# A change to a kernel

A Trainium2 kernel in raw Bass. Each change is traced through the code before it is run; then its result is given, and at the end why.

## The inputs

From the reference program:

~~~python
D_MODEL = 1024
BATCH = 1
SEQ = 512
DEPTH = 1
CTX_LEN = 256
GRID_W = 64
HEAD_DIM = 128
N_Q_HEADS = D_MODEL // HEAD_DIM
N_KV_HEADS = N_Q_HEADS // 4
GQA_GROUP = N_Q_HEADS // N_KV_HEADS
ROPE_AXIS_DIM = HEAD_DIM // 2
ROPE_THETA = 10000.0
Q_BLOCK = 128
CONV_DIM = D_MODEL
CONV_WIDTH = 31
PEER_HEADS = 8
PEER_N_KEYS = 128
PEER_EXPERTS = PEER_N_KEYS * PEER_N_KEYS
PEER_TOPK = 16
PEER_KEY_DIM = 256
PEER_HALF = PEER_KEY_DIM // 2
PEER_CHUNK = 128
N_MOD = 6
EPS = 1e-6
Q_W = N_Q_HEADS * HEAD_DIM
KV_W = N_KV_HEADS * HEAD_DIM
IN_SPLITS = (Q_W, Q_W + KV_W, Q_W + 2 * KV_W, Q_W + 2 * KV_W + 2 * CONV_DIM, Q_W + 2 * KV_W + 2 * CONV_DIM + D_MODEL)
IN_W = IN_SPLITS[-1] + D_MODEL
N_MIXERS = 4
HEAD_DIM_2 = 64
N_Q_HEADS_2 = D_MODEL // HEAD_DIM_2
N_KV_HEADS_2 = 4
GQA_GROUP_2 = N_Q_HEADS_2 // N_KV_HEADS_2
ATTN_Q_DIM = N_Q_HEADS_2 * HEAD_DIM_2
ATTN_KV_DIM = N_KV_HEADS_2 * HEAD_DIM_2
ATTN_IN_DIM = ATTN_Q_DIM + 2 * ATTN_KV_DIM
SWA_WINDOW = 128
def setup_inputs(seed=0):
    out = dict(first_inputs(seed))
    for name, value in second_inputs(seed + 1).items():
        if name != "x":
            out[name + "_2"] = value
    return out
def setup_inputs(seed=0):
    import zlib
    import numpy as np
    out = dict(_drawn_inputs(seed))
    spreads = {}
    factors = {'ctx': 4.949,
     'b_mod': 3.969,
     'norm1_g': 2.966,
     'q_norm_g': 8.0,
     'k_norm_g': 8.0,
     'conv_b': 8.0,
     'conv_ln_g': 3.062,
     'conv_ln_b': 8.0,
     'norm_mix_2': 5.83,
     'norm_ffn_2': 4.054,
     'swa_sinks_2': 30.808}
    for name, (base, spread) in spreads.items():
        noise = np.random.default_rng([zlib.crc32(name.encode()), seed]).standard_normal(out[name].shape)
        drawn = base * np.exp(spread * noise) if base else spread * noise
        out[name] = __import__('jax').numpy.asarray(drawn.astype(out[name].dtype))
    for name, factor in factors.items():
        out[name] = (out[name] * factor).astype(out[name].dtype)
    return out
~~~

## The kernel

This version passes the check below. Parts that the changes do not touch are left out, as marked.

~~~python
from contextlib import ExitStack
import concourse.bass as bass
from concourse import mybir
F32 = mybir.dt.float32
F32R = mybir.dt.float32r
BF16 = mybir.dt.bfloat16
U32 = mybir.dt.uint32
ACT = mybir.ActivationFunctionType
ALU = mybir.AluOpType
AX = mybir.AxisListType
P = 128
D = 1024
KT = D // P
T = 512
TT = T // P
CTX = 256
S1 = T + CTX
ST = S1 // P
NH, NKV = 8, 2
TAPS = 31
PAD = TAPS // 2
GW = T + 2 * PAD
# ... lines 23 to 25 left out
NK = 128
NH2, NKV2, HD2 = 16, 4, 64
FF = 2816
# ... lines 29 to 36 stand in the diff
AO = Q + NH
CO = AO + 2 * KT
WO = CO + 2 * KT
WQ = WO + KT
EU = WQ + HP
# ... lines 42 to 44 left out
GU = SO + KT
DN = GU + 2 * FT
PANELS = DN + FT
# ... lines 48 to 54 stand in the diff
_at = 0
for _name, _n in (("b_mod", MOD_N), ("norm1", KT), ("norm2", KT), ("final1", KT), ("conv_w", KT * TAPS),
                  ("conv_b", KT), ("ln_g", KT), ("ln_b", KT), ("q_g", 1), ("k_g", 1), ("mix", KT), ("ffn", KT),
                  ("final2", KT), ("c", 2 * KT), ("sinks", NH2), ("slopes", NH2), ("ident", P), ("ones", P),
                  ("perm", P), ("iota", P), ("zero", 1)):
    SMALL[_name] = (_at, _n)
    _at += _n
SMALL_N = _at
ARENA = 20736
A_G = 0
A_CONV = A_G + KT * GW
A_K = A_CONV + KT * T
A_V = A_K + NKV * S1
A_Q = A_V + ST * 2 * P
# ... lines 69 to 75 stand in the diff
A_ROT = A_QN + 2 * T
A_VF = A_ROT + 2 * T
# ... lines 78 to 83 stand in the diff
A_STAGE = (0, 8192)
A_V1 = 8192
A_I1 = A_V1 + 64 * TOPK
# ... lines 87 to 95 left out
assert A_KEYS + HP * P <= 16384 and A_BF + T // 2 <= ARENA
A_WR, A_GR, A_Z = 0, 4 * T, 8 * T
A_Q2 = 0
A_K2 = A_Q2 + 8 * T
# ... lines 100 to 106 stand in the diff
        def sb(name, shape, dt=F32):
            return ctx.enter_context(nc.sbuf_tensor(name, shape, dt))
        def sem(name):
            return ctx.enter_context(nc.semaphore(name))
        x = sb("x", [P, KT, T])
        raw = sb("raw", [P, RAW, D])
        whi = sb("whi", [P, SPLIT, D], F32R)
        wlo = sb("wlo", [P, SPLIT, D], F32R)
# ... lines 115 to 118 left out
        sm = sb("sm", [P, SMALL_N])
        mod = sb("mod", [P, MOD_N, 2])
        gs1 = sb("gs1", [P, KT])
        gs1c = sb("gs1c", [P, KT])
        gs2 = sb("gs2", [P, KT])
        c_act = sb("c_act", [P, KT, 2])
        iota_b = sb("iota_b", [P, P], BF16)
        tiny = sb("tiny", [P, 64])
        sq = sb("sq", [P, 2, T])
        rstd = sb("rstd", [P, T])
        nt = sb("nt", [P, 2, T])
        ar = sb("ar", [P, ARENA])
        ps = ctx.enter_context(nc.psum_tensor("ps", [P, 8, T], F32))
        def area(at, *dims):
            n = 1
            for d in dims:
                n *= d
            v = ar[:, at:at + n]
            if len(dims) == 2:
                v = v.rearrange("p (a b) -> p a b", a=dims[0])
            elif len(dims) == 3:
                v = v.rearrange("p (a b c) -> p a b c", a=dims[0], b=dims[1])
            return v
        def col(name, i=0, n=1):
            at = SMALL[name][0] + i
            return sm[:, at:at + n]
        ident, ones, perm = col("ident", 0, P), col("ones", 0, P), col("perm", 0, P)
        f32 = lambda ap: ap.bitcast(F32)
        landed = [sem(f"landed{i}") for i in range(RAW)]
        hi_ready = sem("hi_ready")
        lo_ready = sem("lo_ready")
        used = sem("used")
# ... lines 151 to 158 stand in the diff
        x_ready = sem("x_ready")
# ... lines 160 to 165 stand in the diff
        qs_ready, sc_ready, top_ready, mx_ready, p_ready, rs_ready, pn_ready, pt_ready, pt_done, pv_ready, ohi_ready, o_ready = (
            sem(n) for n in ("qs_ready", "sc_ready", "top_ready", "mx_ready", "p_ready", "rs_ready", "pn_ready", "pt_ready",
                             "pt_done", "pv_ready", "ohi_ready", "o_ready"))
        cv_sum, cv_mu, cv_xc, cv_sq, cv_used, cv_var, cv_rt, cv_rstd, cv_t, cv_act, cv_hi, cv_ready = (
            sem(n) for n in ("cv_sum", "cv_mu", "cv_xc", "cv_sq", "cv_used", "cv_var", "cv_rt", "cv_rstd", "cv_t",
                             "cv_act", "cv_hi", "cv_ready"))
        co_mul = sem("co_mul")
        mhi_ready, m_ready = sem("mhi_ready"), sem("m_ready")
        qk_ready, s_ready, s_done = sem("qk_ready"), sem("s_ready"), sem("s_done")
        lv1, lv2, soft, soft_d, soft_e, ijw_t, ijw = (sem(n) for n in ("lv1", "lv2", "soft", "soft_d", "soft_e", "ijw_t", "ijw"))
        hot_ready, w_ready, w_staged = (sem(n) for n in ("hot_ready", "w_ready", "w_staged"))
        w_out = [sem(f"w_out{i}") for i in range(2)]
        ge_out = [sem(f"ge_out{i}") for i in range(4)]
        wg_in = [sem(f"wg_in{i}") for i in range(4)]
        z_ready, zhi_ready, zlo_ready, y_done = (sem(n) for n in ("z_ready", "zhi_ready", "zlo_ready", "y_done"))
        v2_feat, v2_turned, v2_done = sem("v2_feat"), sem("v2_turned"), sem("v2_done")
        sc2, bias2, mx2, nmx2, e2, snk2, den2, rec2, pn2, pt2, ptc2, pv2, ohi2, o2 = (
            sem(n) for n in ("sc2", "bias2", "mx2", "nmx2", "e2", "snk2", "den2", "rec2", "pn2", "pt2", "ptc2",
                             "pv2", "ohi2", "o2"))
        act_done, dhi_ready, dlo_ready, y2_done, out_done = (
            sem(n) for n in ("act_done", "dhi_ready", "dlo_ready", "y2_done", "out_done"))
        g_pad = area(A_G, KT, GW)
        conv = area(A_CONV, KT, T)
        kT = area(A_K, NKV, S1)
        v_tok = area(A_V, ST, 2 * P)
        qT = area(A_Q, NH, T)
        v_feat = area(A_VF, NKV, S1)
        q_slot = nt
# ... lines 194 to 199 stand in the diff
        prob = area(A_P, 2, S1)
        probT = area(A_PT, 2, ST, P)
        merged = area(A_M, KT, T)
# ... lines 203 to 212 left out
        hot = [v[:, :, :].rearrange("p a b -> p (a b)").bitcast(BF16).rearrange("p (t k n) -> p t k n", t=4, k=4)
               for v in (sq, nt)]
        tok_w = [q_key[:, 0, :], q_key[:, 1, :], rstd[:, :]]
        w_bf = area(A_BF, T // 2).bitcast(BF16)
        q2 = area(A_Q2, 8, T)
        k2 = area(A_K2, 2, T)
# ... lines 219 to 232 stand in the diff
            sp.dma_start(sm[:, :], small).then_inc(small_in, 16)
            def load(g, u):
                sp.dma_start(raw[:, u, :], panels[g]).then_inc(landed[u], 16)
            def load_dyn(i, g0, u):
                sp.wait_ge(lo_ready, i * 4 + (g0 + u - RAW + 1 - U))
                send(i, g0, u)
# ... lines 239 to 283 stand in the diff
            sp.dma_start(keys, keys_d).then_inc(keys_in, 16)
            with sp.Fori(1, (EV - WQ) // 4) as i:
                for u in range(4):
                    load_dyn(i, WQ, u)
            def load_wg(i, u):
                sp.dma_start(w_ring[:, u, :], w_d[bass.ds(i * 4 + u, 1)].rearrange("a p n -> (a p) n")).then_inc(wg_in[u], 16)
                sp.dma_start(ge_ring[:, u, :], ge_d[bass.ds(i * 4 + u, 1)].rearrange("a p n -> (a p) n")).then_inc(wg_in[u], 16)
            for done in w_out:
                sp.wait_ge(done, 16 * 4)
            for u in range(4):
                sp.wait_ge(ge_out[u], 16)
# ... lines 295 to 297 left out
            for done in ge_out:
                sp.wait_ge(done, 16 * (NK // 4))
# ... lines 300 to 315 left out
        def _(pe):
            def panel(g, u, bank, hi, lo, free, ready=None):
# ... lines 318 to 327 left out
                last.then_inc(used, 1)
            def strips(first, count, hi, lo, after=None, ready=None):
# ... lines 330 to 337 left out
                if count > 4:
                    with pe.Fori(1, count // 4) as i:
                        four(i)
            def norm_stats(n, src_width=T):
                for k in range(KT):
# ... lines 343 to 363 stand in the diff
                w_l = wlo[:, wu % SPLIT, k * P:(k + 1) * P]
                pe.matmul(bank, w_h, hi, start=first, stop=False)
                pe.matmul(bank, w_h, lo, start=False, stop=False)
                return pe.matmul(bank, w_l, hi, start=False, stop=last)
            def head_stats(n, slot, width=T):
                pe.wait_ge(ksq, n + 1)
                if not isinstance(n, int) or n:
                    pe.wait_ge(krt, n)
                pe.matmul(ps[:, 4, 0:width], ones, sq[:, slot, 0:width], start=True, stop=True).then_inc(kstat, 1)
            def head_rot(m, slot, normed):
# ... lines 374 to 376 left out
                pe.matmul(ps[:, 5, :], perm, q_n[:, slot, :], start=True, stop=True).then_inc(krot, 1)
            def kv_panel(u):
                g = KV + u
                pe.wait_ge(lo_ready, g + (1 - U))
                pe.wait_ge(bank_free, r_of(g) + 1)
# ... lines 382 to 422 left out
            pe.wait_ge(bank_free, r_of(AO) + 4)
            def att_scores(i, s):
                hu, t = s // TT % 2, s % TT
                b = 2 * (t % 2)
                if t == 0:
                    pe.wait_ge(qs_ready, i * 2 + (s // TT + 1))
                pe.matmul(ps[:, b, :], q_slot[:, hu, t * P:(t + 1) * P], kT[:, hu, 0:T], start=True, stop=True)
                pe.matmul(ps[:, b + 1, 0:CTX], q_slot[:, hu, t * P:(t + 1) * P], kT[:, hu, T:S1], start=True,
                          stop=True).then_inc(sc_ready, 1)
# ... lines 432 to 444 stand in the diff
                last.then_inc(pt_ready, 1)
                if ahead:
                    att_scores(i, s + 2)
                pe.wait_ge(pt_done, n + 1)
                if t == 0:
                    pe.wait_ge(o_ready, i * 2 + (hu + 1))
# ... lines 451 to 458 left out
            with pe.Fori(1, NH // 2 - 1) as i:
                for s in range(2 * TT):
                    att_step(i, s)
            for s in range(2 * TT):
                att_step(NH // 2 - 1, s, s + 2 < 2 * TT)
            pe.wait_ge(o_ready, NH + 2)
            with pe.Fori(0, 2 * KT // 4) as i:
# ... lines 466 to 472 stand in the diff
            last.then_inc(cv_sum, 1)
            for k in range(KT):
                pe.wait_ge(cv_sq, k + 1)
                pe.matmul(ps[:, 5, :], ones, sq[:, k % 2, :], start=(k == 0), stop=(k == KT - 1)).then_inc(cv_used, 1)
            pe.wait_ge(cv_ready, KT)
            with pe.Fori(0, 2 * KT // 4) as i:
# ... lines 479 to 484 stand in the diff
            def key_scores(i, u):
                for v in ((u - 1,) if 0 < u < 4 else (3,) if u == 4 else ()):
                    pe.wait_ge(qk_ready, i * 4 + (v + 1))
                    if not isinstance(i, int) or i:
                        pe.wait_ge(s_done, i * 4 + (v - 3))
                    for t in range(TT):
                        last = pe.matmul(ps[:, 4 + v, t * P:(t + 1) * P], q_key[:, v % 2, t * P:(t + 1) * P],
                                         keys[:, bass.ds(i * 4 + v, 1), :], start=True, stop=True)
# ... lines 493 to 496 left out
            for a in range(3):
                src = ij[:, a, :] if a < 2 else best.rearrange("p a b -> p (a b)")
# ... lines 499 to 549 left out
            pe.wait_ge(bank_free, r_of(SO) + 4)
            pe.wait_ge(v2_done, 2)
            groups = [(b, kt, half) for b in range(TT) for kt in range(2) for half in range(2)]
            def swa_scores(n):
                b, kt, half = groups[n]
                rows_ = slice(half * HD2, (half + 1) * HD2)
                if n >= 2:
                    pe.wait_ge(bias2, 4 * (n - 1))
                for r in range(4):
                    dst = ps[:, 2 * (n % 2) + r // 2, (r % 2) * 256 + (P if b == 0 else 0):(r % 2) * 256 + 256]
                    last = pe.matmul(dst, q2[rows_, kt * 4 + r, b * P:(b + 1) * P],
                                     k2[rows_, kt, max(b - 1, 0) * P:(b + 1) * P], start=True, stop=True)
                last.then_inc(sc2, 1)
            def swa_turn(n):
                b, kt, half = groups[n]
                tiles = (1,) if b == 0 else (0, 1)
                pe.wait_ge(pn2, n + 1)
                if n:
# ... lines 568 to 574 stand in the diff
                tiles = (1,) if b == 0 else (0, 1)
                pe.wait_ge(ptc2, n + 1)
                if n >= 2:
                    pe.wait_ge(o2, n - 1)
                rows_ = slice(half * HD2, (half + 1) * HD2)
                kv = 2 * kt + half
                for s in tiles:
# ... lines 582 to 593 stand in the diff
            norm_stats(5)
            strips(GU, 2 * FT, a_hi, a_lo, ready=(h_ready, 4 * KT))
            pe.wait_ge(bank_free, r_of(DN) + 4)
# ... lines 597 to 607 left out
        def _(act):
            def hi(g, u, i=None):
                act.wait_ge(landed[u % RAW], (g // 4 + rounds(g)) * 16 if i is None else i)
# ... lines 611 to 806 left out
            norm_sq(4, x)
            norm_hi(3, a_hi, lambda k: col("zero"))
# ... lines 809 to 823 stand in the diff
                if b == 0:
                    act.activation(p2T[:, 1, :], ps[:, 5, :], ACT.Copy).then_inc(ptc2, 1)
                else:
                    act.activation(p2T[:, :, :], ps[:, 4:6, :], ACT.Copy).then_inc(ptc2, 1)
            def swa_hi(n):
                b, kt, half = groups[n]
# ... lines 830 to 870 left out
        def _(dve):
# ... lines 872 to 876 left out
            def done(i, first, u):
                dve.wait_ge(used, i * 4 + (first + u + 1))
            def step(i, first, u):
                lo_next(i, first, u)
                dve.wait_ge(used, i * 4 + (first + u + 1))
            def norm_rstd(n, r=rstd[:, :]):
                dve.wait_ge(rt_ready, n + 1)
                dve.reciprocal(r, r).then_inc(rstd_ready, 1)
                dve.wait_ge(rstd_ready, n + 1)
            def norm_apply(m, src, gain, shift, hi_, lo_, width=T, r=rstd[:, :]):
                def low(k):
                    dve.wait_ge(nhi_ready, m * KT + k + 1)
                    dve.scalar_tensor_tensor(lo_[:, k, 0:width], nt[:, k % 2, 0:width], shift(k), f32(hi_[:, k, 0:width]),
                                             ALU.add, ALU.subtract).then_inc(h_ready, 1)
                for k in range(KT):
# ... lines 892 to 895 left out
                        dve.wait_ge(h_ready, m * KT)
                    dve.scalar_tensor_tensor(nt[:, k % 2, 0:width], src[:, k, 0:width], gain(k), r,
# ... lines 898 to 909 stand in the diff
            dve.wait_ge(used, U)
# ... lines 911 to 943 stand in the diff
                dve.wait_ge(krstd, n + 1)
                dve.scalar_tensor_tensor(dst, src, gain, rstd[:, 0:width], ALU.mult, ALU.mult).then_inc(kn, 1)
                dve.wait_ge(kn, n + 1)
            def head_turn(m, slot, dst):
                dve.tensor_tensor(q_rot[:, 0, :], q_n[:, slot, :], cos, ALU.mult).then_inc(kcos, 1)
                dve.wait_ge(krot, m + 1)
                dve.tensor_tensor(q_rot[:, 1, :], ps[:, 5, :], sin, ALU.mult).then_inc(ksin, 1)
                dve.wait_ge(kcos, m + 1)
                dve.wait_ge(ksin, m + 1)
                dve.tensor_tensor(dst, q_rot[:, 0, :], q_rot[:, 1, :], ALU.add).then_inc(k_done, 1)
# ... lines 954 to 956 left out
            dve.sem_inc(bank_free, 1)
# ... lines 958 to 985 left out
            def att_max(i, s):
# ... lines 987 to 989 left out
                dve.tensor_reduce(tiny[:, 4 + t:5 + t], ps[:, 2 * (t % 2):2 * (t % 2) + 2, :].rearrange("p a b -> p (a b)")[:, 0:S1],
                                  AX.X, ALU.max).then_inc(top_ready, 1)
                dve.wait_ge(top_ready, n + 1)
                dve.tensor_scalar(tiny[:, t:t + 1], tiny[:, 4 + t:5 + t], -(P ** -0.5), None, ALU.mult).then_inc(mx_ready, 1)
            def att_lo(m, h, hu):
                dve.wait_ge(ohi_ready, m + 1)
                at = bass.ds(h, 1) if not isinstance(h, int) else slice(h, h + 1)
                dve.tensor_tensor(b_lo[:, at, :], ps[:, 6 + hu, :].unsqueeze(1), f32(b_hi[:, at, :]), ALU.subtract).then_inc(o_ready, 1)
            def att_step(i, s, ahead=True, more=True):
# ... lines 999 to 1001 left out
                dve.reciprocal(tiny[:, 12 + t:13 + t], tiny[:, 8 + t:9 + t]).then_inc(rs_ready, 1)
                dve.wait_ge(rs_ready, n + 1)
                dve.tensor_scalar(prob[:, t % 2, :], prob[:, t % 2, :], tiny[:, 12 + t:13 + t], None, ALU.mult).then_inc(pn_ready, 1)
                if t == 0 and hu == 0:
                    att_queries(i + NH // 2, 1)
                elif t == 0 and more:
# ... lines 1008 to 1013 stand in the diff
                    att_lo(i * 2 - 1, i + (NH // 2 - 1), 1)
            att_queries(0, 0)
            att_max(0, 0)
            att_max(0, 1)
            for s in range(2 * TT):
                att_step(0, s)
            with dve.Fori(1, NH // 2 - 1) as i:
                for s in range(2 * TT):
                    att_step(i, s)
# ... lines 1023 to 1041 stand in the diff
            for k in range(KT):
                dve.tensor_tensor(conv[:, k, :], conv[:, k, :], nt[:, 0, :], ALU.subtract).then_inc(cv_xc, 1)
            dve.wait_ge(cv_rt, 1)
            dve.reciprocal(rstd[:, :], rstd[:, :]).then_inc(cv_rstd, 1)
            dve.wait_ge(cv_rstd, 1)
            dve.wait_ge(cv_xc, KT)
            for k in range(KT + 1):
                if k < KT:
                    if k >= 2:
                        dve.wait_ge(cv_act, k - 1)
                    dve.tensor_tensor(nt[:, k % 2, :], conv[:, k, :], rstd[:, :], ALU.mult).then_inc(cv_t, 1)
                if k:
                    dve.wait_ge(cv_hi, k)
# ... lines 1055 to 1060 stand in the diff
                        dve.wait_ge(gate_ready, p + (2 * KT + 1))
                        dve.tensor_tensor(nt[:, u // 2, :], sq[:, u // 2, :], ps[:, u, :], ALU.mult).then_inc(co_mul, 1)
# ... lines 1063 to 1068 stand in the diff
            def add_to_x(first, count, gain, ready0, arrived):
                with dve.Fori(0, count // 4) as i:
                    for u in range(4):
                        arrived(i, first, u)
                        n = i * 4 + u
                        xn = x[:, bass.ds(n, 1), :]
                        if gain is None:
                            dve.tensor_tensor(xn, ps[:, u, :], xn, ALU.add).then_inc(x_ready, 1)
                        else:
                            dve.scalar_tensor_tensor(xn, ps[:, u, :], mod[:, bass.ds(n + gain, 1), 0], xn, ALU.mult, ALU.add).then_inc(x_ready, 1)
                        dve.wait_ge(x_ready, n + (ready0 + 1))
                        dve.sem_inc(bank_free, 1)
# ... lines 1081 to 1138 left out
            at = lambda c, o: A + c * words + o
# ... lines 1140 to 1201 left out
            def one_hot(n, v):
                for t in range(4):
                    at = bass.ds(n * 4 + t, 1) if not isinstance(n, int) else slice(n * 4 + t, n * 4 + t + 1)
# ... lines 1205 to 1215 left out
            def weigh(i, u):
                n = i * 4 + u
                slot, times = u % 4, u // 4
# ... lines 1219 to 1251 left out
            for u in range(2):
                dve.wait_ge(used, SW + u + 1)
                dve.tensor_copy(k2[:, u, :], ps[:, u, :]).then_inc(bank_free, 1)
            for u in range(2):
                dve.wait_ge(used, SW + u + 3)
                dve.tensor_copy(v2_feat_sb[:, u, :], ps[:, 2 + u, :]).then_inc(v2_feat, 1)
            dve.wait_ge(v2_feat, 2)
            dve.sem_inc(bank_free, 2)
# ... lines 1260 to 1262 left out
            with dve.Fori(0, 2) as i:
                for u in range(4):
                    step(i, SW + 4, u)
                    dve.tensor_scalar(q2[:, bass.ds(i * 4 + u, 1), :], ps[:, u, :], HD2 ** -0.5, None, ALU.mult).then_inc(bank_free, 1)
# ... lines 1267 to 1303 stand in the diff
                dve.wait_ge(ohi2, n + 1)
                at = slice(b * P, (b + 1) * P)
                dve.tensor_tensor(b_lo[rows_, kt * 4:kt * 4 + 4, at], ps[rows_, 6 + n % 2, :].rearrange("p (r t) -> p r t", r=4),
                                  f32(b_hi[rows_, kt * 4:kt * 4 + 4, at]), ALU.subtract).then_inc(o2, 1)
            dve.wait_ge(dist_in, 16)
            dve.wait_ge(bank_free, r_of(SO) + 4)
# ... lines 1310 to 1344 left out
            for k in range(KT):
                dve.tensor_tensor(x[:, k, :], ps[:, k, :], x[:, k, :], ALU.add).then_inc(y2_done, 1)
            norm_rstd(6)
            dve.wait_ge(y2_done, KT)
            for k in range(KT):
                dve.scalar_tensor_tensor(x[:, k, :], x[:, k, :], col("final2", k), rstd[:, :], ALU.mult, ALU.mult).then_inc(out_done, 1)
        @block.gpsimd
        def _(pool):
            nc.gpsimd.memset(g_pad[:, :, 0:PAD], 0.0)
            nc.gpsimd.memset(g_pad[:, :, PAD + T:GW], 0.0).then_inc(pad_ready, 1)
            pool.wait_ge(small_in, 16)
            def lo(g, u):
                pool.wait_ge(hi_ready, g + (1 - U))
                nc.gpsimd.tensor_tensor(wlo[:, u % SPLIT, :], raw[:, u % RAW, :], f32(whi[:, u % SPLIT, :]), ALU.subtract).then_inc(lo_ready, 1)
            with pool.Fori(0, (AO - U) // 4) as i:
                for u in range(4):
                    lo(i * 4 + (U + u), u)
            lo(AO, 0)
# ... lines 1363 to 1369 stand in the diff
                    nc.gpsimd.tensor_tensor(tmp, g_pad[:, n, j:j + T], col("conv_w", n * TAPS + j).to_broadcast([P, T]),
                                            ALU.mult).then_inc(pool_mul, 1)
                    pool.wait_ge(pool_mul, i * TAPS + j + 1)
                    nc.gpsimd.tensor_tensor(conv[:, n, :], tmp, conv[:, n, :] if j else col("conv_b", n).to_broadcast([P, T]),
                                            ALU.add).then_inc(pool_tap, 1)
            with pool.Fori(0, (EV - AO) // 4) as i:
                for u in range(4):
                    lo(i * 4 + (AO + 1 + u), u + 1)
def kernel(**inputs):
# ... lines 1379 to 1393 left out
    conv_a, conv_b = w_in[qkv:qkv + KT], w_in[qkv + KT:qkv + 2 * KT]
# ... lines 1395 to 1415 left out
    for d in range(P):
        first = d % half < quarter
        perm[d + quarter if first else d - quarter, d] = -1.0 if first else 1.0
    gap = (P + np.arange(P))[:, None] - np.arange(2 * P)[None, :]
    dist = np.where((gap >= 0) & (gap < P), gap, 1e30).astype(f)
    dist = np.stack([dist, np.full_like(dist, 1e30)], axis=1)
    slopes = -np.exp2(-8.0 * np.arange(1, NH2 + 1, dtype=f) / NH2).astype(f)
    wide = lambda v: np.broadcast_to(v, (P, v.shape[-1]))
    parts = {
        "b_mod": tiles(a["b_mod"][0]), "norm1": tiles(a["norm1_g"][0]), "norm2": tiles(a["norm2_g"][0]),
        "final1": tiles(a["final_norm_g"]), "conv_w": a["conv_dw"][0].T.reshape(KT, P, TAPS).transpose(1, 0, 2).reshape(P, -1),
        "conv_b": tiles(a["conv_b"][0]), "ln_g": tiles(a["conv_ln_g"][0]), "ln_b": tiles(a["conv_ln_b"][0]),
# ... lines 1428 to 1447 left out
~~~

## The check

Each version is built for the chip and then run in the instruction-level simulator with its race detector on. The run must end, and the outputs must be finite and agree with the reference within bounds. A version can fail by a data race, a semaphore race, a deadlock, NaN or inf, wrong values, a read of memory that it has not written, or a refusal by the build. The simulator fills memory that was never written with NaN and refuses most reads of bytes that still belong to an earlier tile.

## Change 1, to the kernel above

~~~diff
--- before.py
+++ after.py
@@ -29,8 +29,9 @@
 FT = FF // P
 EPS = 1e-6
 MOD_N = 6 * KT
+RAW_SLOTS = 4
 MOD1 = 2 * KT
-MOD_RING = KT
+MOD_RING = RAW_SLOTS
 U = MOD1
 KV = U + 2 * KT
 Q = KV + 4
@@ -48,7 +49,7 @@
 E_SOFT = 52
 E_TURN = 52
 E_W = 56
-RAW = 4
+RAW = RAW_SLOTS
 SPLIT = 2
 BANKS = 4
 SMALL = {}
@@ -69,7 +70,7 @@
 A_TMP = A_Q + NH * T
 A_X = A_TMP + T
 A_MOD = A_CONV
-A_XCTX = A_X
+A_XCTX = A_MOD + (MOD1 - MOD_RING) * D
 A_COS = A_X
 A_SIN = A_COS + T
 A_QN = A_SIN + T
@@ -78,6 +79,9 @@
 A_P = A_X
 A_PT = A_P + 2 * S1
 A_M = A_X
+A_MOD2 = A_K
+A_FOLD = A_MOD2 + RAW_SLOTS * D
+assert A_FOLD + 4 * P <= A_TMP
 A_XEND = A_X + 4608
 assert A_XEND <= ARENA
 A_S = 0
@@ -100,7 +104,7 @@
 A_V2 = A_K2 + 2 * T
 A_DIST = A_V2 + TT * 2 * P
 A_S2 = A_DIST + 2 * 256
-A_PT2 = A_S2 + 2 * 1024
+A_PT2 = A_S2 + 3 * 1024
 A_FF = 0
 def build(nc, panels, mod2_d, small, xT_d, ctxT_d, rope_d, keys_d, dist_d, w_d, ge_d, out):
     with ExitStack() as ctx:
@@ -151,8 +155,11 @@
         bank_free = sem("bank_free")
         small_in, x_in, ctx_in, rope_in, keys_in, dist_in = (
             sem(n) for n in ("small_in", "x_in", "ctx_in", "rope_in", "keys_in", "dist_in"))
-        c_ready, mod_done, mod2_used = sem("c_ready"), sem("mod_done"), sem("mod2_used")
-        mod_in = [sem(f"mod_in{i}") for i in range(2)]
+        c_ready, mod_done = sem("c_ready"), sem("mod_done")
+        mod_in = [sem(f"mod_in{i}") for i in range(3)]
+        folds = sem("folds")
+        folds2, summed2 = sem("folds2"), sem("summed2")
+        mod2_in = [sem(f"mod2_in{i}") for i in range(4)]
         sq_ready, sq_used, rt_ready, rstd_ready = (
             sem(n) for n in ("sq_ready", "sq_used", "rt_ready", "rstd_ready"))
         nt_ready, nhi_ready, h_ready = (sem(n) for n in ("nt_ready", "nhi_ready", "h_ready"))
@@ -160,6 +167,7 @@
         gate_ready, pair_done = sem("gate_ready"), sem("pair_done")
         pad_ready, tap_done, pool_mul, pool_tap = (
             sem(n) for n in ("pad_ready", "tap_done", "pool_mul", "pool_tap"))
+        tap5_done = sem("tap5_done")
         ksq, kstat, krt, krstd, kn, krot, kcos, ksin, k_done = (
             sem(n) for n in ("ksq", "kstat", "krt", "krstd", "kn", "krot", "kcos", "ksin", "k_done"))
         v_feat_ready, v_turned, v_done = sem("v_feat_ready"), sem("v_turned"), sem("v_done")
@@ -194,6 +202,9 @@
         x_ctx = area(A_XCTX, KT, CTX)
         rstd_c = area(A_XCTX + KT * CTX, CTX)
         mod_panels = area(A_MOD, MOD1 - MOD_RING, D)
+        fold1 = nt[:, :, :].rearrange("p a b -> p (a b)").rearrange("p (s c n) -> p s c n", s=4, c=2)
+        mod2_ring = area(A_MOD2, RAW, D)
+        fold2 = area(A_FOLD, 4, P)
         cos, sin = area(A_COS, T), area(A_SIN, T)
         q_n = area(A_QN, 2, T)
         q_rot = area(A_ROT, 2, T)
@@ -219,14 +230,13 @@
         v2 = area(A_V2, TT, 2 * P)
         v2_feat_sb = area(A_S2, 2, T)
         dist = area(A_DIST, 2, 256)
-        s2 = area(A_S2, 2, 1024)
+        s2 = area(A_S2, 3, 1024)
         p2T = area(A_PT2, 2, 512)
         hid = area(A_FF, FT, T)
         def r_of(g):
             return g - U if g < EV else g - U - NK
         def rounds(g):
-            return 1 + (MOD_RING - MOD1) // RAW + ((MOD_N - MOD1) // RAW if g > AO else 0)
-        MOD2_ROUND = AO // RAW + rounds(AO)
+            return 1 + (MOD_RING - MOD1) // RAW
         block = ctx.enter_context(nc.Block())
         @block.sync
         def _(sp):
@@ -239,45 +249,46 @@
             def send(i, g0, u):
                 sp.dma_start(raw[:, (g0 + u) % RAW, :],
                              panels[bass.ds(i * 4 + (g0 + u), 1)].rearrange("a p n -> (a p) n")).then_inc(landed[(g0 + u) % RAW], 16)
-            sp.dma_start(x[:, :, :], xT_d).then_inc(x_in, 16)
             for u in range(RAW):
                 load(u, u)
-            sp.dma_start(x_ctx, ctxT_d).then_inc(ctx_in, 16)
-            for h in range(2):
+            def load_mod(h):
                 at = slice(MOD_RING + h * RAW, MOD_RING + (h + 1) * RAW)
                 sp.dma_start(mod_panels[:, h * RAW:(h + 1) * RAW, :], panels[at].rearrange("a p n -> p a n")).then_inc(mod_in[h], 16)
+            load_mod(0)
+            load_mod(1)
+            sp.dma_start(x[:, :, :], xT_d).then_inc(x_in, 16)
+            load_mod(2)
+            sp.dma_start(x_ctx, ctxT_d).then_inc(ctx_in, 16)
             for u in range(RAW):
                 sp.wait_ge(used, u + 1)
-                load(RAW + u, u)
-            for u in range(RAW):
-                sp.wait_ge(used, MOD1 - RAW + u + 1)
                 load(U + u, u)
             with sp.Fori(0, (KV - U - RAW) // 4) as i:
                 for u in range(4):
                     load_dyn(i, U + RAW, u)
             sp.wait_ge(h_ready, 2 * KT)
             sp.dma_start(area(A_COS, 2, T), rope_d).then_inc(rope_in, 16)
-            with sp.Fori(0, (AO - KV) // 4) as i:
+            with sp.Fori(0, (CO + RAW - KV) // 4) as i:
                 for u in range(4):
                     load_dyn(i, KV, u)
-            load_dyn(0, AO, 0)
-            def load_mod2(i, u):
-                sp.dma_start(raw[:, (u + 1) % 4, :], mod2_d[bass.ds(i * 4 + u, 1)].rearrange("a p n -> (a p) n")).then_inc(landed[(u + 1) % 4], 16)
-            for u in range(4):
-                sp.wait_ge(lo_ready, AO - 3 + u + 1 - U)
-                load_mod2(0, u)
-            with sp.Fori(1, (MOD_N - MOD1) // 4) as i:
-                for u in range(4):
-                    sp.wait_ge(mod2_used, i * 4 + (u - 3))
-                    load_mod2(i, u)
-            for u in range(4):
-                sp.wait_ge(mod2_used, MOD_N - MOD1 - 3 + u)
-                send(0, AO + 1, u)
-            for u in range(1, 4):
-                load_dyn(0, AO + 4, u)
-            with sp.Fori(0, (WQ - AO - 8) // 4) as i:
-                for u in range(4):
-                    load_dyn(i, AO + 8, u)
+            def load_mod2(n, slot):
+                sp.dma_start(mod2_ring[:, slot, :], mod2_d[bass.ds(n, 1)].rearrange("a p n -> (a p) n")).then_inc(mod2_in[slot], 16)
+            sp.wait_ge(o_ready, NH + 2)
+            for n in range(4):
+                load_mod2(n, n)
+            def co_load(i, u, beside=True):
+                load_dyn(i, CO + RAW, u)
+                if beside:
+                    sp.wait_ge(folds2, i * 64 + (u + 1) * 16)
+                    for c in range(2):
+                        load_mod2(i * 8 + (2 * u + c + 4), (2 * u + c) % 4)
+            with sp.Fori(0, 3) as i:
+                for u in range(4):
+                    co_load(i, u)
+            for u in range(4):
+                co_load(3, u, u < 2)
+            with sp.Fori(0, (WQ - WO - RAW) // 4) as i:
+                for u in range(4):
+                    load_dyn(i, WO + RAW, u)
             for u in range(4):
                 load_dyn(0, WQ, u)
             sp.wait_ge(h_ready, 3 * KT)
@@ -343,21 +354,29 @@
                     pe.wait_ge(sq_ready, n * KT + k + 1)
                     pe.matmul(ps[:, 4, 0:src_width], ones, sq[:, k % 2, 0:src_width], start=(k == 0),
                               stop=(k == KT - 1)).then_inc(sq_used, 1)
-            norm_stats(0)
-            pe.wait_ge(rt_ready, 1)
-            norm_stats(1, CTX)
-            pe.wait_ge(c_ready, 1)
-            for n in (*range(RAW), *range(MOD_RING, MOD1), *range(RAW, MOD_RING)):
-                if n < MOD_RING:
-                    pe.wait_ge(landed[n % RAW], (n // RAW + 1) * 16)
-                    src = raw[:, n % RAW, :]
-                else:
-                    pe.wait_ge(mod_in[(n - MOD_RING) // RAW], 16)
-                    src = mod_panels[:, n - MOD_RING, :]
+            def mod_panel(n, src):
                 for k in range(KT):
                     last = pe.matmul(ps[:, 7, 2 * n:2 * n + 2], src[:, k * P:(k + 1) * P], c_act[:, k, :],
                                      start=(k == 0), stop=(k == KT - 1))
                 last.then_inc(used, 1)
+            def mod_sums(h):
+                for n in range(MOD_RING + h * RAW, MOD_RING + (h + 1) * RAW):
+                    pe.wait_ge(folds, (n - MOD_RING + 1) * 2 * KT)
+                    for c in range(2):
+                        last = pe.matmul(ps[:, 7, 2 * n + c:2 * n + c + 1], fold1[:, n % 4, c, :], ones[:, 0:1], start=True, stop=True)
+                    last.then_inc(used, 1)
+            pe.wait_ge(c_ready, 1)
+            for n in range(MOD_RING):
+                pe.wait_ge(landed[n], 16)
+                mod_panel(n, raw[:, n, :])
+            mod_sums(0)
+            norm_stats(0)
+            pe.wait_ge(mod_in[2], 16)
+            for n in range(MOD_RING + 2 * RAW, MOD1):
+                mod_panel(n, mod_panels[:, n - MOD_RING, :])
+            mod_sums(1)
+            pe.wait_ge(rt_ready, 1)
+            norm_stats(1, CTX)
             strips(U, 2 * KT, a_hi, a_lo, ready=(h_ready, 0))
             def split3(bank, wu, k, hi, lo, first, last):
                 w_h = whi[:, wu % SPLIT, k * P:(k + 1) * P]
@@ -432,13 +451,6 @@
             def att_step(i, s, ahead=True):
                 n = i * (2 * TT) + s
                 hu, t = s // TT, s % TT
-                pe.wait_ge(landed[(t + 1) % 4], (i * 2 + (MOD2_ROUND + (s + 1) // 4)) * 16)
-                if not isinstance(n, int) or n:
-                    pe.wait_ge(pt_done, n)
-                for k in range(KT):
-                    last = pe.matmul(ps[:, 5, bass.ds(i * (4 * TT) + (3 * P + 2 * s), 2)], raw[:, (t + 1) % 4, k * P:(k + 1) * P], c_act[:, k, :],
-                                     start=(k == 0), stop=(k == KT - 1))
-                last.then_inc(mod2_used, 1)
                 pe.wait_ge(pn_ready, n + 1)
                 for j in range(ST):
                     last = pe.transpose(ps[:, 4 + j // 3, (j % 3) * P:(j % 3 + 1) * P], prob[:, t % 2, j * P:(j + 1) * P], ident)
@@ -466,7 +478,8 @@
                 for u in range(4):
                     hi, lo = (a_hi, a_lo) if u % 2 == 0 else (b_hi, b_lo)
                     panel(i * 4 + (AO + u), u, ps[:, u, :], hi, lo, i * 4 + (r_of(AO) + u + 1))
-            pe.wait_ge(tap_done, 6 * TAPS)
+            pe.wait_ge(tap_done, 5 * TAPS)
+            pe.wait_ge(tap5_done, TAPS)
             pe.wait_ge(pool_tap, 2 * TAPS)
             for k in range(KT):
                 last = pe.matmul(ps[:, 4, :], ones, conv[:, k, :], start=(k == 0), stop=(k == KT - 1))
@@ -479,6 +492,10 @@
                 for u in range(4):
                     hi, lo = (a_hi, a_lo) if u % 2 == 0 else (b_hi, b_lo)
                     panel(i * 4 + (CO + u), u, ps[:, u, :], hi, lo, i * 4 + (r_of(CO) + u + 1))
+                    pe.wait_ge(folds2, i * 64 + (u + 1) * 16)
+                    for c in range(2):
+                        pe.matmul(ps[:, 6, bass.ds(i * 8 + (2 * u + c), 1)], fold2[:, (2 * u + c) % 4, :], ones[:, 0:1],
+                                  start=True, stop=True).then_inc(summed2, 1)
             strips(WO, KT, a_hi, a_lo, ready=(m_ready, 0))
             norm_stats(2)
             pe.wait_ge(keys_in, 16)
@@ -568,7 +585,7 @@
                     pe.wait_ge(ptc2, n)
                 for s in tiles:
                     for r in range(4):
-                        last = pe.transpose(ps[:, 4 + s, r * P:(r + 1) * P], s2[:, n % 2, r * 256 + s * P:r * 256 + (s + 1) * P], ident)
+                        last = pe.transpose(ps[:, 4 + s, r * P:(r + 1) * P], s2[:, n % 3, r * 256 + s * P:r * 256 + (s + 1) * P], ident)
                 last.then_inc(pt2, 1)
             def swa_values(n):
                 b, kt, half = groups[n]
@@ -582,12 +599,12 @@
                     last = pe.matmul(ps[rows_, 6 + n % 2, :], v2[:, b - 1 + s, kv * HD2:(kv + 1) * HD2], p2T[:, s, :],
                                      start=(s == tiles[0]), stop=(s == 1))
                 last.then_inc(pv2, 1)
-            swa_scores(0)
-            swa_scores(1)
+            for n in range(3):
+                swa_scores(n)
             for n in range(len(groups)):
                 swa_turn(n)
-                if n + 2 < len(groups):
-                    swa_scores(n + 2)
+                if n + 3 < len(groups):
+                    swa_scores(n + 3)
                 swa_values(n)
             pe.wait_ge(o2, len(groups))
             strips(SO, KT, b_hi, b_lo)
@@ -809,15 +826,12 @@
             only_panels(SW, 12)
             groups = [(b, kt, half) for b in range(TT) for kt in range(2) for half in range(2)]
             def swa_exp(n):
-                o = 32 * (n % 2)
-                act.wait_ge(nmx2, n + 1)
+                o = 16 * (n % 3)
+                act.wait_ge(nmx2, 2 * (n + 1))
                 for r in range(4):
-                    last = act.activation(s2[:, n % 2, r * 256:(r + 1) * 256], s2[:, n % 2, r * 256:(r + 1) * 256], ACT.Exp,
-                                          bias=tiny[:, o + 4 + r:o + 5 + r], accum_out=tiny[:, o + 8 + r:o + 9 + r])
-                    last.then_inc(e2, 1)
-                for r in range(4):
-                    h = 8 * groups[n][1] + 4 * groups[n][2] + r
-                    act.activation(tiny[:, o + 12 + r:o + 13 + r], col("sinks", h), ACT.Exp, bias=tiny[:, o + 4 + r:o + 5 + r]).then_inc(snk2, 1)
+                    act.activation(s2[:, n % 3, r * 256:(r + 1) * 256], s2[:, n % 3, r * 256:(r + 1) * 256], ACT.Exp,
+                                   bias=tiny[:, o + 4 + r:o + 5 + r], accum_out=tiny[:, o + 8 + r:o + 9 + r]).then_inc(e2, 1)
+                act.activation(tiny[:, o + 12:o + 16], tiny[:, o + 12:o + 16], ACT.Exp).then_inc(snk2, 1)
             def swa_out(n):
                 b, kt, half = groups[n]
                 act.wait_ge(pt2, n + 1)
@@ -898,12 +912,29 @@
                                              ALU.mult, ALU.mult).then_inc(nt_ready, 1)
                 low(KT - 2)
                 low(KT - 1)
+            def fold(chains_, sem_, base):
+                count = len(chains_)
+                for k in range(KT):
+                    for c, (dst, src, cond) in enumerate(chains_):
+                        w, by = src[:, k * P:(k + 1) * P], c_act[:, k, cond:cond + 1]
+                        if k == 0:
+                            dve.tensor_scalar(dst, w, by, None, ALU.mult).then_inc(sem_, 1)
+                        else:
+                            dve.wait_ge(sem_, base + ((k - 1) * count + c + 1))
+                            dve.scalar_tensor_tensor(dst, w, by, dst, ALU.mult, ALU.add).then_inc(sem_, 1)
+            dve.wait_ge(c_ready, 1)
+            for n in range(MOD_RING, MOD_RING + 2 * RAW):
+                if n % 4 == 0:
+                    dve.wait_ge(mod_in[n // 4 - 1], 16)
+                if n >= MOD_RING + RAW:
+                    dve.wait_ge(used, n - RAW + 1)
+                fold([(fold1[:, n % 4, c, :], mod_panels[:, n - MOD_RING, :], c) for c in range(2)], folds, (n - MOD_RING) * 2 * KT)
             norm_rstd(0)
             norm_rstd(1, rstd_c)
             def add_bias(src, first, last, gains):
-                n = last - first
-                dve.tensor_tensor(mod[:, first:last, :], src.rearrange("p (n c) -> p n c", c=2),
-                                  col("b_mod", first, n).unsqueeze(2).to_broadcast([P, n, 2]), ALU.add).then_inc(mod_done, 1)
+                n, cs = last - first, src.shape[-1] // (last - first)
+                dve.tensor_tensor(mod[:, first:last, 0:cs], src.rearrange("p (n c) -> p n c", c=cs),
+                                  col("b_mod", first, n).unsqueeze(2).to_broadcast([P, n, cs]), ALU.add).then_inc(mod_done, 1)
                 dve.wait_ge(mod_done, 1 if first == 0 else 4)
                 for dst, at, c, gname in gains:
                     dve.scalar_tensor_tensor(dst[:, :], mod[:, at:at + KT, c], 1.0, col(gname, 0, KT), ALU.add, ALU.mult).then_inc(mod_done, 1)
@@ -911,33 +942,34 @@
             add_bias(ps[:, 7, 0:2 * MOD1], 0, MOD1, ((gs1, KT, 0, "norm1"), (gs1c, KT, 1, "norm1")))
             dve.sem_inc(bank_free, BANKS)
             dve.sem_inc(o_ready, 2)
+            dve.sem_inc(summed2, 4)
             dve.wait_ge(mod_done, 3)
             norm_apply(0, x, lambda k: gs1[:, k:k + 1], lambda k: mod[:, k, 0:1], a_hi, a_lo)
             norm_apply(1, x_ctx, lambda k: gs1c[:, k:k + 1], lambda k: mod[:, k, 1:2], b_hi, b_lo, CTX, rstd_c)
-            def taps(i, odd, lo_tap, hi_tap):
-                for j in range(lo_tap, hi_tap):
-                    n = i * TAPS + (odd * (KT // 2) * TAPS + j)
-                    acc = conv[:, bass.ds(i * 2 + odd, 1), :]
-                    src = g_pad[:, bass.ds(i * 2 + odd, 1), j:j + T]
-                    w = sm[:, bass.ds(i * (2 * TAPS) + (SMALL["conv_w"][0] + odd * TAPS + j), 1)]
-                    if j == 0:
-                        b = sm[:, bass.ds(i * 2 + (SMALL["conv_b"][0] + odd), 1)]
-                        dve.tensor_scalar(acc, src, w, b, ALU.mult, ALU.add).then_inc(tap_done, 1)
-                    else:
-                        dve.wait_ge(tap_done, n)
-                        dve.scalar_tensor_tensor(acc, src, w, acc, ALU.mult, ALU.add).then_inc(tap_done, 1)
+            def tap(tile, j, done_, n, first):
+                at = slice(tile, tile + 1) if isinstance(tile, int) else bass.ds(tile, 1)
+                src = g_pad[:, at, j:j + T] if isinstance(j, int) else g_pad[:, at, bass.ds(j, T)]
+                w = sm[:, bass.ds(tile * TAPS + j + SMALL["conv_w"][0], 1)]
+                acc = conv[:, at, :]
+                if first:
+                    b = sm[:, bass.ds(tile + SMALL["conv_b"][0], 1)]
+                    dve.tensor_scalar(acc, src, w, b, ALU.mult, ALU.add).then_inc(done_, 1)
+                else:
+                    dve.wait_ge(done_, n)
+                    dve.scalar_tensor_tensor(acc, src, w, acc, ALU.mult, ALU.add).then_inc(done_, 1)
             dve.wait_ge(pad_ready, 1)
-            with dve.Fori(0, KT // 2) as i:
-                for u in range(4):
+            with dve.Fori(0, 2) as i:
+                for u in range(KT):
                     if u % 2:
-                        done(i, U, u)
-                        p = i * 2 + u // 2
+                        p = i * (KT // 2) + u // 2
+                        dve.wait_ge(used, i * KT + (U + u + 1))
                         dve.wait_ge(gate_ready, p + 1)
-                        dve.tensor_tensor(g_pad[:, bass.ds(p, 1), PAD:PAD + T], sq[:, u // 2, :], ps[:, u - 1, :],
+                        dve.tensor_tensor(g_pad[:, bass.ds(p, 1), PAD:PAD + T], sq[:, u // 2 % 2, :], ps[:, (u - 1) % 4, :],
                                           ALU.mult).then_inc(pair_done, 1)
                         dve.wait_ge(pair_done, p + 1)
                         dve.sem_inc(bank_free, 2)
-                        taps(i, 0, u // 2 * 16, min(u // 2 * 16 + 16, TAPS))
+                        for j in range(u // 2 * 8, min(u // 2 * 8 + 8, TAPS)):
+                            tap(i, j, tap_done, i * TAPS + j, j == 0)
             def head_norm(n, src, gain, dst, width=T):
                 dve.wait_ge(krt, n + 1)
                 dve.reciprocal(rstd[:, 0:width], rstd[:, 0:width]).then_inc(krstd, 1)
@@ -1008,6 +1040,8 @@
                     att_queries(i + 1, 0)
                 if ahead:
                     att_max(i, s + 2)
+                if not isinstance(n, int) or n < TAPS:
+                    tap(2, n, tap_done, n + 2 * TAPS, isinstance(n, int) and n == 0)
                 if t == 1 and hu:
                     att_lo(i * 2, i, 0)
                 elif t == 1 and (not isinstance(i, int) or i):
@@ -1023,19 +1057,18 @@
             for s in range(2 * TT):
                 att_step(NH // 2 - 1, s, s + 2 < 2 * TT, False)
             att_lo(NH - 1, NH - 1, 1)
-            dve.wait_ge(mod2_used, MOD_N - MOD1)
-            add_bias(ps[:, 5, 3 * P:3 * P + 2 * (MOD_N - MOD1)], MOD1, MOD_N, ((gs2, 4 * KT, 0, "norm2"),))
-            dve.wait_ge(mod_done, 5)
-            with dve.Fori(0, 2) as i:
-                for u in range(KT):
-                    if u % 2:
-                        p = i * (KT // 2) + u // 2
-                        dve.wait_ge(used, i * KT + (AO + u + 1))
-                        dve.wait_ge(gate_ready, p + (KT + 1))
-                        dve.tensor_tensor(merged[:, bass.ds(p, 1), :], sq[:, u // 2 % 2, :], ps[:, u % 4, :], ALU.mult).then_inc(co_mul, 1)
-                        dve.wait_ge(co_mul, p + 1)
-                        dve.sem_inc(bank_free, 2)
-                        taps(i, 1, u // 2 * 8, min(u // 2 * 8 + 8, TAPS))
+            for p in range(KT):
+                dve.wait_ge(used, AO + 2 * p + 2)
+                dve.wait_ge(gate_ready, KT + p + 1)
+                dve.tensor_tensor(merged[:, p, :], sq[:, p % 2, :], ps[:, 2 * p % 4 + 1, :], ALU.mult).then_inc(co_mul, 1)
+                dve.wait_ge(co_mul, p + 1)
+                dve.sem_inc(bank_free, 2)
+                for j in range(p % 4 * 8, min(p % 4 * 8 + 8, TAPS)):
+                    tap(3 + p // 4, j, tap_done, (3 + p // 4) * TAPS + j, j == 0)
+                    j5 = p * 4 + j % 8 // 2
+                    if j % 2 and j5 < TAPS:
+                        tap(5, j5, tap5_done, j5, j5 == 0)
+            tap(5, TAPS - 1, tap5_done, TAPS - 1, False)
             dve.wait_ge(cv_sum, 1)
             dve.tensor_scalar(nt[:, 0, :], ps[:, 4, :], 1.0 / D, None, ALU.mult).then_inc(cv_mu, 1)
             dve.wait_ge(cv_mu, 1)
@@ -1055,6 +1088,12 @@
                     dve.tensor_tensor(b_lo[:, k - 1, :], sq[:, (k - 1) % 2, :], f32(b_hi[:, k - 1, :]), ALU.subtract).then_inc(cv_ready, 1)
             with dve.Fori(0, KT // 2) as i:
                 for u in range(4):
+                    n = i * 8 + 2 * u
+                    dve.wait_ge(summed2, n + 2)
+                    for c in range(2):
+                        slot = (2 * u + c) % 4
+                        dve.wait_ge(mod2_in[slot], i * 32 + (u // 2 + 1) * 16)
+                    fold([(fold2[:, (2 * u + c) % 4, :], mod2_ring[:, (2 * u + c) % 4, :], 0) for c in range(2)], folds2, n * KT)
                     if u % 2:
                         done(i, CO, u)
                         p = i * 2 + u // 2
@@ -1063,6 +1102,9 @@
                         dve.wait_ge(co_mul, p + (KT + 1))
                         dve.sem_inc(bank_free, 2)
                         dve.tensor_tensor(merged[:, bass.ds(p, 1), :], merged[:, bass.ds(p, 1), :], nt[:, u // 2, :], ALU.add).then_inc(pair_done, 1)
+            dve.wait_ge(summed2, MOD_N - MOD1 + 4)
+            add_bias(ps[:, 6, 0:MOD_N - MOD1], MOD1, MOD_N, ((gs2, 4 * KT, 0, "norm2"),))
+            dve.wait_ge(mod_done, 5)
             for k in range(KT):
                 dve.wait_ge(mhi_ready, k + 1)
                 dve.tensor_tensor(a_lo[:, k, :], merged[:, k, :], f32(a_hi[:, k, :]), ALU.subtract).then_inc(m_ready, 1)
@@ -1267,37 +1309,38 @@
             groups = [(b, kt, half) for b in range(TT) for kt in range(2) for half in range(2)]
             def swa_bias(n):
                 b, kt, half = groups[n]
-                o = 32 * (n % 2)
+                o = 16 * (n % 3)
                 dve.wait_ge(sc2, n + 1)
-                if n >= 2:
-                    dve.wait_ge(pt2, n - 1)
+                if n >= 3:
+                    dve.wait_ge(pt2, n - 2)
                 if b == 0:
                     for r in range(4):
                         h = 8 * kt + 4 * half + r
-                        dve.tensor_scalar(s2[:, n % 2, r * 256:r * 256 + P], dist[:, 1, 0:P], col("slopes", h), None, ALU.mult)
+                        dve.tensor_scalar(s2[:, n % 3, r * 256:r * 256 + P], dist[:, 1, 0:P], col("slopes", h), None, ALU.mult)
                 for r in range(4):
                     h = 8 * kt + 4 * half + r
                     at = P if b == 0 else 0
-                    dve.scalar_tensor_tensor(s2[:, n % 2, r * 256 + at:(r + 1) * 256], dist[:, 0, at:256], col("slopes", h),
+                    dve.scalar_tensor_tensor(s2[:, n % 3, r * 256 + at:(r + 1) * 256], dist[:, 0, at:256], col("slopes", h),
                                              ps[:, 2 * (n % 2) + r // 2, (r % 2) * 256 + at:(r % 2) * 256 + 256],
                                              ALU.mult, ALU.add).then_inc(bias2, 1)
                 dve.wait_ge(bias2, 4 * (n + 1))
-                dve.tensor_reduce(tiny[:, o:o + 4], s2[:, n % 2, :].rearrange("p (r n) -> p r n", r=4), AX.X, ALU.max).then_inc(mx2, 1)
+                dve.tensor_reduce(tiny[:, o:o + 4], s2[:, n % 3, :].rearrange("p (r n) -> p r n", r=4), AX.X, ALU.max).then_inc(mx2, 1)
                 dve.wait_ge(mx2, 2 * n + 1)
                 h = 8 * kt + 4 * half
                 dve.tensor_tensor(tiny[:, o:o + 4], tiny[:, o:o + 4], col("sinks", h, 4), ALU.max).then_inc(mx2, 1)
                 dve.wait_ge(mx2, 2 * n + 2)
                 dve.tensor_scalar(tiny[:, o + 4:o + 8], tiny[:, o:o + 4], -1.0, None, ALU.mult).then_inc(nmx2, 1)
+                dve.tensor_tensor(tiny[:, o + 12:o + 16], col("sinks", h, 4), tiny[:, o:o + 4], ALU.subtract).then_inc(nmx2, 1)
             def swa_norm(n):
-                o = 32 * (n % 2)
+                o = 16 * (n % 3)
                 dve.wait_ge(e2, 4 * (n + 1))
-                dve.wait_ge(snk2, 4 * (n + 1))
-                dve.tensor_tensor(tiny[:, o + 16:o + 20], tiny[:, o + 8:o + 12], tiny[:, o + 12:o + 16], ALU.add).then_inc(den2, 1)
+                dve.wait_ge(snk2, n + 1)
+                dve.tensor_tensor(tiny[:, o + 8:o + 12], tiny[:, o + 8:o + 12], tiny[:, o + 12:o + 16], ALU.add).then_inc(den2, 1)
                 dve.wait_ge(den2, n + 1)
-                dve.reciprocal(tiny[:, o + 20:o + 24], tiny[:, o + 16:o + 20]).then_inc(rec2, 1)
+                dve.reciprocal(tiny[:, o + 12:o + 16], tiny[:, o + 8:o + 12]).then_inc(rec2, 1)
                 dve.wait_ge(rec2, n + 1)
-                pr = s2[:, n % 2, :].rearrange("p (r n) -> p r n", r=4)
-                dve.tensor_tensor(pr, pr, tiny[:, o + 20:o + 24].unsqueeze(2).to_broadcast([P, 4, 256]), ALU.mult).then_inc(pn2, 1)
+                pr = s2[:, n % 3, :].rearrange("p (r n) -> p r n", r=4)
+                dve.tensor_tensor(pr, pr, tiny[:, o + 12:o + 16].unsqueeze(2).to_broadcast([P, 4, 256]), ALU.mult).then_inc(pn2, 1)
             def swa_lo(n):
                 b, kt, half = groups[n]
                 rows_ = slice(half * HD2, (half + 1) * HD2)
@@ -1363,7 +1406,7 @@
             tmp = area(A_TMP, T)
             pool.wait_ge(pair_done, KT)
             for i in range(2):
-                n = 2 * i + 5
+                n = i + 6
                 for j in range(TAPS):
                     if i or j:
                         pool.wait_ge(pool_tap, i * TAPS + j)
~~~

### Trace

1. The hunks in order.
 - Constants: `MOD_RING` 8 to 4, `RAW_SLOTS`, `A_XCTX`, `A_MOD2`, `A_FOLD`, and `A_PT2` behind three `s2` slots.
 - Semaphores: `mod2_used` goes; `folds`, `folds2`, `summed2`, `mod2_in[4]` and `tap5_done` come; `mod_in` has three.
 - Views: `fold1` over `nt`, `mod2_ring`, `fold2`, `s2` of 3. `rounds` loses its last term.
 - SP: load order, `load_mod`, `co_load` with mod2 loads.
 - PE: `mod_panel`, `mod_sums` into bank 7; mod2 matmuls leave `att_step`; waits on `5 * TAPS` and `tap5_done`; sums into bank 6; three SWA scores in flight.
 - ACT: `swa_exp`, one sink exp per group.
 - DVE: `fold`, `add_bias`, `tap`, taps in three phases, SWA slots of `tiny`.
 - Pool: tiles 6 and 7.

2. Arena. `A_CONV`=8*542=4336, `A_K`=8432, `A_V`=9968, `A_Q`=11504, `A_TMP`=15600, `A_X`=16112. `mod_panels` holds 12*1024 words, 4336 to 16624. `x_ctx` follows to 18672 and `rstd_c` to 18928, below 20736. Does the rope load at 16112 land on live bytes? It waits `h_ready, 2 * KT`, after both norm applications and all panel products. Closed.

3. Modulation, first part. PE raises `used` to 4 by panels 0..3 and to 8 by `mod_sums(0)`; panels 12..15 bring 12 and `mod_sums(1)` 16. DVE folds n=4..11, 16 increments of `folds` each. For n=4 PE waits 16, for n=11 it waits 128. Slot reuse at n=8 waits `used` 5, which is the sum of panel 4; n=11 waits 8. `nt` is rewritten by `norm_apply` only after `dve.wait_ge(used, U)`, U=16. Each sum is a complete one-matmul group with `start=True`; the Trainium skill's page on PSUM says that the flag clears bits and not data, so the other columns of bank 7 survive. ACT's order of `c_act` against the first norm is left out, so the new PE order against it cannot be tested.

4. Panel counts. KV=32, AO=44, CO=60, WO=76, WQ=84. Slot u gets panel u, then U+u, so panel 16 is the second landing: `16//4 + rounds` = 4-2 = 2, 32 in the semaphore. SP loads 20..31, then 32..63 in eight trips, then 64..79 by `co_load`, then 80..83, then WQ. Nothing is skipped.

5. Taps in the U phase. `Fori(0, 2)`, u=1,3,5,7: p=i*4+u//2 and `used` at i*8+16+u+1. Trip 0 does tile 0 with j 0..7, 8..15, 16..23, 24..30; trip 1 does tile 1. `g_pad` tile i is written at pair p=i at the latest when i=0, and in trip 0 for tile 1. `tap_done` ends at 62.

6. Attention. Removing the mod2 block also removes `pe.wait_ge(pt_done, n)`. Can step n's transposes overwrite banks 4 and 5 early? Step n-1 still executes `pe.wait_ge(pt_done, n + 1)` with its own n, which is the same value. Closed. Tile 2 uses tap n: 0..7 static, 8..23 in the loop, 24..30 at the end, with `n < TAPS` excluding 31. The largest slice is 30+512=542=`GW`. `tap_done` reaches 93.

7. The AO phase on DVE. Tiles 3 and 4: p=0..3 give j 0..30 of tile 3, waits 93+j, then p=4..7 give tile 4, ending at 155 = 5*31. That chain closes. The tile 5 chain is nested in the same j loop: `j5 = p * 4 + j % 8 // 2`, issued when `j % 2 and j5 < TAPS`. Does every trip supply four odd j?
 - p=0: j=1,3,5,7 gives j5=0,1,2,3; `tap5_done` 4.
 - p=1: j=9,11,13,15 gives 4..7; count 8.
 - p=2: j=17,19,21,23 gives 8..11; count 12.
 - p=3: the range is `range(24, min(32, 31))`, j=24..30. The odd ones are 25, 27, 29, giving 12, 13, 14; count 15. j=31, which would give j5=15, is cut off.
 - p=4: j=1 gives j5=16.

8. That next call is `tap(5, 16, tap5_done, 16, False)`, which takes the branch `dve.wait_ge(done_, n)` with n=16. Only 15 increments have been issued. Does another engine raise `tap5_done`? In the diff only `tap` increments it, and only DVE calls `tap`. The semaphore is new in this change, so omitted unchanged lines have no such name to increment. The closing `tap(5, TAPS - 1, ...)` is later on the same DVE stream. The wait cannot be met.

9. Could the final call have been the compensation for tap 15? At p=7 the odd j 25, 27, 29 give 28, 29, 30, so tap 30 is already issued and the last line issues it again. The total would be 31, as PE's `pe.wait_ge(tap5_done, TAPS)` wants, but the order of waits stops at 16 first. Even with the wait ignored, tile 5 would lack tap 15 and have tap 30 twice.

10. Who is held up? DVE stops at p=4 and cannot issue p=5's `bank_free` increments, so PE runs out of free banks in the AO panels and also never passes `tap5_done`; SP stops behind `lo_ready`.

11. Remaining places, briefly. `mod2_ring` (8432 to 12528) and `fold2` (to 13040) lie over `kT`, `v_tok` and part of `qT`, and are loaded after `o_ready` 10, when the last attention output is done. In `co_load`, trip 0 loads panels 4 and 5 after `folds2` 16, when slots 0 and 1 are folded. DVE waits `summed2` n+2 with a preload of 4, so n=4 needs 6, two real sums. These counts agree.

12. SWA. `swa_scores(n+3)` waits `bias2` 4(n+2), so group n+1, with the same bank parity, has been read. `tiny` slots are 0..47, each reused after `pt2` has passed the old group. `nmx2` rises by 2 and is waited for as 2(n+1). The loops that call these on ACT and DVE are left out. No fault shows in the printed part.

13. Forecast. The one certain fault is the skipped tap 15 of tile 5: DVE is expected to wait for `tap5_done` 16 with 15 reachable, on every schedule. It comes before PE can finish the convolution statistics, and the wrong tap set behind it would not be reached. The run should stop in a deadlock.

Verdict before the run: it deadlocks (chance of passing: 2 in 100).

### Result

The version deadlocked.

~~~text
DeadlockException: Deadlock detected!
simulate(): machine quiescent with 51 timeline(s) still parked — deadlock:
  core 0 I-12020: parked on SemWait { wait: SyncWait { sync_type: semaphore, id: 104, ant_name: Some("hi_ready"), wait_mode: sem_ge_reg, wait_value: None, wait_reg: Some("Pool_tmp_12017") }, receive_overhead_ns: 35 }
  core 0 I-12050: parked on SemWait { wait: SyncWait { sync_type: semaphore, id: 105, ant_name: Some("lo_ready"), wait_mode: sem_ge_reg, wait_value: None, wait_reg: Some("SP_tmp_182") }, receive_overhead_ns: 0 }
  core 0 I-12117: parked on SemWait { wait: SyncWait { sync_type: semaphore, id: 106, ant_name: Some("used"), wait_mode: sem_ge_reg, wait_value: None, wait_reg: Some("Activation_tmp_5975") }, receive_overhead_ns: 4 }
  core 0 I-1913: parked on SemWait { wait: SyncWait { sync_type: semaphore, id: 107, ant_name: Some("bank_free"), wait_mode: sem_ge_reg, wait_value: None, wait_reg: Some("PE_tmp_1909") }, receive_overhead_ns: 29 }
[cut]
~~~

## Trying a fix

Steps 7 to 9 found this fault. The message, cut before any VectorE line, shows its wake: PE on `bank_free`, ScalarE on `used`, SP on `lo_ready`, Pool on `hi_ready`. Tile 5 needs four calls at p=3 and no thirty-second call.

~~~diff
--- before.py
+++ after.py
@@ -1067,7 +1067,6 @@
                     tap(3 + p // 4, j, tap_done, (3 + p // 4) * TAPS + j, j == 0)
                     j5 = p * 4 + j % 8 // 2
-                    if j % 2 and j5 < TAPS:
+                    if j % 2 == 0 and j5 < TAPS:
                         tap(5, j5, tap5_done, j5, j5 == 0)
-            tap(5, TAPS - 1, tap5_done, TAPS - 1, False)
             dve.wait_ge(cv_sum, 1)
             dve.tensor_scalar(nt[:, 0, :], ps[:, 4, :], 1.0 / D, None, ALU.mult).then_inc(cv_mu, 1)
~~~

Even j give four calls in every trip: p=3 has 24, 26, 28, 30 and yields 12 to 15; p=7 yields 28 to 30, and 31 is excluded. `tap5_done` then ends at 31, each tap once, and tap 30 is not repeated. No space or bank changes. The risk is a fault behind the stop: the bank 6 sums, the reloaded ring or the three SWA slots, whose calling loops are left out. Their printed counts agree, so passing is likely. Chance of passing: 86 in 100.

The patched version passed the check.

The run confirms that the chain reaches its end and the values agree with the reference; the patched version was not run on a chip. The patch cures the fault and keeps the interleaving of tiles 3, 4 and 5. Both edits ran together, so neither is proven alone. In the forecast, "four calls in every trip" is false: p=7 makes three, 28 to 30. No other printed chain shows the slip.

## Why change 1 failed

A wait that only the waiting engine's own increments could satisfy cannot be met when too few of them stand before it in that engine's stream. Before the change, `taps` used j both as tap and in the count n, so a clipped range shortened both alike. A chip would hang too: the Trainium skill's page on debugging hangs names unsatisfiable semaphore waits as a usual cause. That is not run.

The trace in hindsight. The forecast was right, and by the real cause. Steps 7 and 8 decided it, and step 9's recount holds: 12+3+12+3 is 30, and the closing call makes 31. Of the doubled tap 30 and the missing tap 15, the patched version has neither. Step 10's `bank_free` and `lo_ready` stalls appear in the message. Step 3 left the order of `c_act` against the first norm open, and step 12 left the SWA call loops on ACT and DVE open, since those lines are left out. The patched version's pass settles both for the simulator only.

To carry over. When one chain of steps is interleaved inside another's loop, list the inner indices at each trip where the outer range is clipped. A total that matches the final wait does not show that each intermediate wait is reachable.
